# A change to a kernel

A Trainium2 kernel in raw Bass. Each change is traced through the code before it is run; then its result is given, and at the end why.

## The inputs

From the reference program:

~~~python
D_MODEL = 1024
BATCH = 1
SEQ = 512
DEPTH = 2
N_MIXERS = 2
NORM_EPS = 1e-6
MLA_HEADS = 8
MLA_Q_LORA = 384
MLA_KV_LORA = 256
MLA_NOPE = 128
MLA_ROPE = 64
MLA_V = 128
ROPE_THETA = 10000.0
ATTN_QBLOCK = 128
HG_HEADS = 8
HG_DK = D_MODEL // HG_HEADS
HG_DV = D_MODEL // HG_HEADS
HG_CHUNK = 64
PEER_HEADS = 8
PEER_NKEYS = 128
PEER_EXPERTS = PEER_NKEYS * PEER_NKEYS
PEER_QDIM = 256
PEER_HALF = PEER_QDIM // 2
PEER_TOPK = 16
PEER_TBLOCK = 128
kernel_name = 'hybrid_mla_hgrn2_peer'
_drawn_inputs = setup_inputs
def setup_inputs(seed: int = 0) -> dict:
    key = jax.random.key(seed)
    ks = jax.random.split(key, 20)
    n_a = (DEPTH + N_MIXERS - 1) // N_MIXERS
    n_b = DEPTH // N_MIXERS
    F = HG_HEADS * HG_DK
    E = HG_HEADS * HG_DV
    def nrm(k, shape, scale):
        return jax.random.normal(k, shape, jnp.float32) * scale
    def gain(k, shape):
        return 1.0 + 0.02 * jax.random.normal(k, shape, jnp.float32)
    return {
        'x': nrm(ks[0], (BATCH, SEQ, D_MODEL), 1.0),
        'positions': jnp.broadcast_to(jnp.arange(SEQ, dtype=jnp.int32), (BATCH, SEQ)),
        'ln_mix': gain(ks[1], (DEPTH, D_MODEL)),
        'ln_ffn': gain(ks[2], (DEPTH, D_MODEL)),
        'ln_final': gain(ks[3], (D_MODEL,)),
        'mla_w_in': nrm(ks[4], (n_a, D_MODEL, MLA_Q_LORA + MLA_KV_LORA + MLA_ROPE), D_MODEL ** -0.5),
        'mla_q_norm': gain(ks[5], (n_a, MLA_Q_LORA)),
        'mla_w_q_up': nrm(ks[6], (n_a, MLA_Q_LORA, MLA_HEADS * (MLA_NOPE + MLA_ROPE)), MLA_Q_LORA ** -0.5),
        'mla_kv_norm': gain(ks[7], (n_a, MLA_KV_LORA)),
        'mla_w_kv_up': nrm(ks[8], (n_a, MLA_KV_LORA, MLA_HEADS * (MLA_NOPE + MLA_V)), MLA_KV_LORA ** -0.5),
        'mla_w_out': nrm(ks[9], (n_a, MLA_HEADS * MLA_V, D_MODEL), (MLA_HEADS * MLA_V) ** -0.5),
        'hg_w_in': nrm(ks[10], (n_b, D_MODEL, 2 * F + 2 * E), D_MODEL ** -0.5),
        'hg_lb': nrm(ks[11], (DEPTH, F), 0.5),
        'hg_out_norm': gain(ks[12], (n_b, E)),
        'hg_w_out': nrm(ks[13], (n_b, E, D_MODEL), E ** -0.5),
        'peer_w_q': nrm(ks[14], (DEPTH, D_MODEL, PEER_HEADS * PEER_QDIM), D_MODEL ** -0.5),
        'peer_sub_keys': nrm(ks[15], (DEPTH, PEER_HEADS, 2, PEER_NKEYS, PEER_HALF), PEER_HALF ** -0.5),
        'peer_u': nrm(ks[16], (DEPTH, PEER_EXPERTS, D_MODEL), D_MODEL ** -0.5),
        'peer_v': nrm(ks[17], (DEPTH, PEER_EXPERTS, D_MODEL), (PEER_HEADS * PEER_TOPK) ** -0.5),
    }
def setup_inputs(seed=0):
    import zlib
    import numpy as np
    out = dict(_drawn_inputs(seed))
    spreads = {}
    factors = {'ln_mix': 3.158,
     'ln_ffn': 41.147,
     'ln_final': 9.027,
     'mla_q_norm': 8.0,
     'mla_kv_norm': 8.0,
     'hg_out_norm': 18.052}
    for name, (base, spread) in spreads.items():
        noise = np.random.default_rng([zlib.crc32(name.encode()), seed]).standard_normal(out[name].shape)
        drawn = base * np.exp(spread * noise) if base else spread * noise
        out[name] = __import__('jax').numpy.asarray(drawn.astype(out[name].dtype))
    for name, factor in factors.items():
        out[name] = (out[name] * factor).astype(out[name].dtype)
    return out
~~~

## The kernel

This version passes the check below. Parts that the changes do not touch are left out, as marked.

~~~python
from contextlib import ExitStack
import numpy as np
import concourse.bass as bass
from concourse import mybir
ALU = mybir.AluOpType
ACT = mybir.ActivationFunctionType
AX = mybir.AxisListType
F32 = mybir.dt.float32
F32R = mybir.dt.float32r
BF16 = mybir.dt.bfloat16
F16 = mybir.dt.float16
I32 = mybir.dt.int32
U32 = mybir.dt.uint32
P = 128
SEQ, DM = 512, 1024
TT = SEQ // P
KC = DM // P
HEADS = 8
EPS = 1e-6
Q_LORA, KV_LORA, NOPE, ROPE = 384, 256, 128, 64
QC, VC = Q_LORA // P, KV_LORA // P
ATT_SCALE = float(NOPE + ROPE) ** -0.5
THETA = 10000.0
NKEYS, TOPK = 128, 16
HK = HEADS * TOPK
LEVELS = 7
LOWEST = -3.0e38
# ... lines 28 to 33 left out
RING = 4
# ... lines 35 to 46 left out
BASE, N_TILES = {}, 0
for _name, _n in STREAM:
    BASE[_name] = N_TILES
# ... lines 50 to 60 left out
class Banks:
    def __init__(self):
        self.bank, self.before, self.ready, self.frees = {}, {}, {}, {}
        self.signals = 0
        self.count = {"act": 0, "dve": 0, "exp": 0, "state": 0, "kd": 0, "sum": 0}
        self.turn, self.last = {}, {}
    def add(self, key, frees, tile=None, banks=tuple(range(8))):
        n = self.turn.get(banks, 0)
        self.turn[banks] = n + 1
        bank = self.bank[key] = banks[n % len(banks)]
        self.before[key] = self.last.get(bank)
        self.last[bank] = key
        if tile is None:
            self.signals += 1
            self.ready[key] = ("ps_ready", self.signals)
        else:
            self.ready[key] = ("tile_used", tile + 1)
        self.count[frees] += 1
        self.frees[key] = (frees, self.count[frees])
# ... lines 80 to 95 left out
def plan():
    b = Banks()
    def norm(k):
        for c in range(KC):
            b.add(("xT", k, c), "dve")
    def eight(name, last_tile, frees):
        for n in range(8):
# ... lines 103 to 111 stand in the diff
    for m in range(8):
        end = 2 * m + 1
        b.add(("k_up", m), "act", BASE["k_up"] + end // 8 if end % 8 == 7 else None)
    eight("v_up", BASE["v_up"] + VC - 1, "act")
    for n in range(4 * HEADS + 2):
        if n < 4 * HEADS:
            b.add(("s", n), "exp", None, (0, 1, 2))
        if n >= 2:
            b.add(("pT", n - 2), "act", None, (3, 4, 5))
            if n % 4 == 1:
                b.add(("o", (n - 2) // 4), "dve", None, (6, 7))
# ... lines 123 to 149 left out
def model(nc, x, pos, consts, masks, gains, fgain, mla_t, hg_t, pq_t, keys_t, u_t, v_t, out):
    jobs = plan()
    ctx = ExitStack()
    with ctx:
# ... lines 154 to 156 left out
        def sem(name):
            if name not in sems:
                sems[name] = ctx.enter_context(nc.semaphore(name))
            return sems[name]
# ... lines 161 to 168 left out
        resid = sb("resid", [P, TT, DM])
# ... lines 170 to 173 left out
        stat = sb("stat", [P, 16])
# ... lines 175 to 184 left out
        def cut(offset, *shape):
            n = int(np.prod(shape))
            ap = arena[:, offset:offset + n]
            if len(shape) == 1:
                return ap
            names = "abcd"[:len(shape)]
            return ap.rearrange(f"p ({' '.join(names)}) -> p {' '.join(names)}", **dict(zip(names, shape)))
        zT = cut(0, 7, SEQ)
        cosT, sinT = cut(3584, SEQ), cut(4096, SEQ)
        tmp = cut(4608, 4, SEQ)
        qn, kn = cut(6656, HEADS, SEQ), cut(10752, HEADS, SEQ)
        qr, kr = cut(14848, 4, SEQ), cut(16896, SEQ)
# ... lines 197 to 203 stand in the diff
        gate_ld = cut(4096, 2, SEQ, GF)
        scores = cut(4096, TT, 16, NKEYS)
        val = cut(12288, 16, TOPK)
        ixu = cut(12544, 16, TOPK).bitcast(U32)
# ... lines 208 to 231 left out
        lbt = cut(R0 + 5504, 4, KC)
        final_gain = cut(0, DM)
        final = cut(1024, TT, DM)
        ps_ready, tile_used = sem("ps_ready"), sem("tile_used")
# ... lines 236 to 241 stand in the diff
        gate_loaded = [sem(f"gate_loaded{n}") for n in range(2)]
        gelu_done = sem("gelu_done")
        gate_moved = sem("gate_moved")
        gates_made = sem("gates_made")
        onehots = sem("onehots")
        def PSb(key):
            return PS[:, jobs.bank[key], :]
        def ready(eng, key):
            name, count = jobs.ready[key]
            eng.wait_ge(sem(name), count)
        def free(ins, key):
            return ins.then_inc(freed[jobs.frees[key][0]], 1)
        def was_freed(eng, key):
            frees, count = jobs.frees[key]
            eng.wait_ge(freed[frees], count)
        blocks = {
            "z": mla_t, "pq0": pq_t[0], "u0": u_t[0], "v0": v_t[0], "hg_q": hg_t, "pq1": pq_t[1],
            "u1": u_t[1], "v1": v_t[1],
# ... lines 260 to 262 left out
        def _(sp):
            def load_tile(n, src, slot):
                if not isinstance(n, int) or n >= RING:
                    sp.wait_ge(lo_ready, n - (RING - 1))
                sp.dma_start(w_raw[:, slot, :], src).then_inc(landed[slot], 16)
            def load_range(name, count, first=0):
# ... lines 269 to 286 stand in the diff
                                 act_st[:, j, :]).then_inc(act_stored[j], 16)
                def store_gates(turn, b):
                    groups = HALF_TOK // 4
                    sp.wait_ge(gate_moved, turn * (2 * groups) + (b + 1) * groups + SEQ // 4 * layer + 2)
                    sp.dma_start(
# ... lines 292 to 322 left out
                for j in range(H_SLOTS):
                    sp.wait_ge(act_stored[j], 16 * TURNS * (layer + 1))
                for b in range(2):
                    sp.wait_ge(gate_stored[b], 16 * (TURNS - ROUTED_TURN) * (layer + 1))
                def v_turn(i, first):
                    for j in range(UNROLL):
                        if not (first and j < RING):
                            load_v(i * UNROLL + j, j)
                        if j % GF == 0:
                            b = j // GF
                            if not first:
                                sp.wait_ge(sem("product_made"), i * UNROLL + (j - GF + NKEYS * layer))
# ... lines 335 to 337 left out
                        if not first:
                            sp.wait_ge(sem("product_made"), i * UNROLL + (j - UNROLL + 1 + NKEYS * layer))
# ... lines 340 to 347 left out
            sp.wait_ge(sem("final_free"), 1)
            sp.dma_start(final_gain, fgain.partition_broadcast(P)).then_inc(sem("fgain_in"), 16)
            for t in range(TT):
                sp.wait_ge(sem("final_made"), t + 1)
                sp.dma_start(out[t * P:(t + 1) * P, :], final[:, t, :]).then_inc(sem("out_done"), 16)
            sp.wait_ge(sem("out_done"), 16 * TT)
        @block.gpsimd
        def _(pool):
            def low(n, slot):
                pool.wait_ge(hi_ready, n + 1)
                pool.tensor_tensor(w_lo[:, slot, :], w_raw[:, slot, :], f32(w_hi[:, slot, :]),
                                   ALU.subtract).then_inc(lo_ready, 1)
# ... lines 360 to 365 left out
        def _(act):
            step = [0]
            def chain(ins):
                step[0] += 1
                ins.then_inc(sem("act_step"), 1)
                act.wait_ge(sem("act_step"), step[0])
            def high(n, slot, lap):
                act.wait_ge(landed[slot], lap * 16 + 16)
                if not isinstance(n, int) or n >= RING:
                    act.wait_ge(tile_used, n - (RING - 1))
                act.activation(w_hi[:, slot, :], w_raw[:, slot, :], ACT.Copy).then_inc(hi_ready, 1)
            def next_high(n):
# ... lines 378 to 417 stand in the diff
            for m in range(16):
                if m < 8:
                    ready(act, ("q_up", m))
                    free(act.activation(qn[:, m, :], PSb(("q_up", m)), ACT.Copy), ("q_up", m))
                for b in range(3 * m, 3 * m + 3):
                    if b % 8 == 7:
                        next_high(BASE["q_up"] + b // 8)
            for m in range(8):
                ready(act, ("k_up", m))
# ... lines 427 to 435 left out
            def exponent(n):
                w = (n % 4 + 1) * P
                act.wait_ge(sem("bias"), n + 1)
                free(act.activation(prob[:, n % 2, 0:w], PSb(("s", n))[:, 0:w], ACT.Exp,
                                    bias=stat[:, 12 + n % 2:13 + n % 2], scale=ATT_SCALE,
                                    accum_out=stat[:, 14 + n % 2:15 + n % 2]), ("s", n))
            for n in range(2):
                exponent(n)
            for n in range(4 * HEADS):
                h, qt = n // 4, n % 4
                ready(act, ("pT", n))
                if qt == 0 and h >= 2:
                    ready(act, ("o", h - 2))
                free(act.activation(pT[:, h % 2, 0:qt + 1, qt * P:(qt + 1) * P],
                                    PSb(("pT", n))[:, 0:(qt + 1) * P].rearrange("p (j q) -> p j q", q=P),
                                    ACT.Copy), ("pT", n))
                if n + 2 < 4 * HEADS:
                    exponent(n + 2)
                if n >= 6 and (n - 6) % 4 == 0 or n == 4 * HEADS - 1:
# ... lines 455 to 468 stand in the diff
                        ready(act, (f"sc{layer}", n - 2))
                    free(act.activation(qT[:, n % 2, :], PSb((f"pq{layer}", n)), ACT.Copy),
                         (f"pq{layer}", n))
                    next_high(bq + n)
# ... lines 473 to 480 left out
                def move_gates(turn, q):
# ... lines 482 to 485 left out
                    act.activation(
                        gate_st[:, b].rearrange("p g t f -> p t g f")[:, 4 * k:4 * k + 4],
                        PS[:, 4 + q % 2, :].rearrange("p (t g f) -> p t g f", t=4, f=GF),
                        ACT.Copy, scale=1.0 / GATE_UNIT).then_inc(gate_moved, 1)
# ... lines 490 to 504 left out
                def product_high(c, j):
                    act.wait_ge(sem("product_made"), c + (NKEYS * layer + 1))
# ... lines 507 to 512 left out
                def v_turn(i, n):
                    for j in range(n):
                        high(i * UNROLL + (bv + j + RING), (bv + j) % RING,
                             i * (UNROLL // RING) + (bv + j + RING) // RING)
                        product_high(i * UNROLL + (j + RING), j)
# ... lines 518 to 527 stand in the diff
                next_high(BASE["hg_q"] + n)
            for n in range(8):
                ready(act, ("hg_f", n))
                ins = free(act.activation(gb[:, n, :], PSb(("hg_f", n)), ACT.Sigmoid), ("hg_f", n))
                next_high(BASE["hg_f"] + n)
            for n in range(8):
                ready(act, ("hg_g", n))
                free(act.activation(gg_[:, n, :], PSb(("hg_g", n)), ACT.Silu), ("hg_g", n))
                next_high(BASE["hg_g"] + n)
# ... lines 537 to 552 left out
            for h in range(HEADS):
# ... lines 554 to 558 left out
                for k in range(8):
# ... lines 560 to 568 left out
                    if k == 2:
                        ready(act, ("kd", h))
# ... lines 571 to 574 left out
            head_out(HEADS - 1)
            for h in range(HEADS):
                was_freed(act, ("hss", h))
                act.activation(gk[:, h, :], gk[:, h, :], ACT.Sqrt).then_inc(sem("head_root"), 1)
# ... lines 579 to 585 stand in the diff
        @block.vector
        def _(dve):
            step = [0]
            def chain(ins):
                step[0] += 1
                ins.then_inc(sem("dve_step"), 1)
# ... lines 592 to 594 left out
            def mean_square(k, t):
                dve.wait_ge(sem("squares"), TT * k + t + 1)
                dve.tensor_scalar(stat[:, 4 + t:5 + t], stat[:, t:t + 1], 1.0 / DM, EPS, ALU.mult, ALU.add)\
                   .then_inc(sem("mean"), 1)
# ... lines 599 to 630 stand in the diff
            chain(dve.tensor_scalar(angle, turns, const[:, C_INV:C_INV + 1], None, ALU.mult))
            for n in range(2):
                r = tmp[:, n, :]
                chain(dve.tensor_scalar(turns, angle, INV_2PI, 0.25 * n, ALU.mult, ALU.add))
                chain(dve.tensor_scalar(turns, turns, ROUNDER, None, ALU.add))
                chain(dve.tensor_scalar(turns, turns, ROUNDER, None, ALU.subtract))
                chain(dve.scalar_tensor_tensor(r, turns, -TWO_PI[0], angle, ALU.mult, ALU.add))
                chain(dve.scalar_tensor_tensor(r, turns, -TWO_PI[1], r, ALU.mult, ALU.add))
                chain(dve.scalar_tensor_tensor(r, turns, -TWO_PI[2], r, ALU.mult, ALU.add))
                if n == 1:
                    chain(dve.tensor_scalar(r, r, 0.5 * np.pi, None, ALU.add))
# ... lines 642 to 648 stand in the diff
                    return
                free(dve.tensor_tensor(tmp[:, 2, :], swapped, sinT, ALU.mult), key)
                was_freed(dve, key)
                chain(dve.tensor_tensor(dst, dst, tmp[:, 2, :], ALU.add))
            for m in range(5):
                was_freed(dve, ("z", m))
                dve.tensor_tensor(qn[:, m, :], zT[:, m, :], zT[:, m, :], ALU.mult)\
# ... lines 656 to 664 stand in the diff
                     ("zss", n))
                was_freed(dve, ("zss", n))
                dve.sem_inc(sem("latent_mean"), 1)
            for n in range(2):
                dve.wait_ge(sem("latent_root"), n + 1)
                chain(dve.reciprocal(tmp[:, n, :], tmp[:, n, :]))
            for m in range(5):
                g = G_AT["q"] + m if m < QC else G_AT["kv"] + m - QC
# ... lines 673 to 682 stand in the diff
            was_freed(dve, ("q_up", 11))
            for j in range(4):
                ready(dve, ("q_up", 12 + j))
                rotate(qr[:, j, :], None, PSb(("q_up", 12 + j)), ("q_up", 12 + j))
            dve.sem_inc(sem("rotated"), 1)
            def row_max(n):
                qt = n % 4
                s = PSb(("s", n))
                ready(dve, ("s", n))
# ... lines 692 to 695 left out
                dve.tensor_scalar(stat[:, 12 + n % 2:13 + n % 2], stat[:, 4 + n % 2:5 + n % 2],
                                  -ATT_SCALE, None, ALU.mult).then_inc(sem("bias"), 1)
            for n in range(2):
                row_max(n)
            for n in range(4 * HEADS):
                w = (n % 4 + 1) * P
                was_freed(dve, ("s", n))
                chain(dve.reciprocal(stat[:, 6 + n % 2:7 + n % 2], stat[:, 14 + n % 2:15 + n % 2]))
                dve.tensor_scalar(prob[:, n % 2, 0:w], prob[:, n % 2, 0:w], stat[:, 6 + n % 2:7 + n % 2],
                                  None, ALU.mult).then_inc(sem("prob"), 1)
# ... lines 706 to 708 left out
                    h = (n - 7) // 4
                    dve.wait_ge(sem("o_high"), h + 1)
                    free(dve.tensor_tensor(x_lo[:, h, :], PSb(("o", h)), f32(x_hi[:, h, :]), ALU.subtract),
                         ("o", h))
# ... lines 713 to 719 stand in the diff
                    for g in range(groups):
                        ins = dve.max(values(g)[:, part], source(g))
                    chain(ins)
                    for g in range(groups):
                        ins = dve.max_index(places(g)[:, part], values(g)[:, part], source(g))
                    if half == 0:
                        for g in range(groups):
                            ins = dve.match_replace(source(g), values(g)[:, part], source(g), LOWEST)
                    chain(ins)
            def route(layer, t):
# ... lines 730 to 741 left out
                for s in range(2):
                    chain(dve.tensor_tensor(hot, wide(halff[:, s, :], [P, HK, TOPK], 2),
                                            wide(iota[:, 0:TOPK], [P, HK, TOPK], 1), ALU.is_equal))
                    chain(dve.tensor_tensor(picked.rearrange("p (h k) a -> p h k a", h=HEADS), cand,
                                            wide(i4[:, :, s], full, 2), ALU.mult))
                    chain(dve.tensor_reduce(ids[:, s, t, :], picked, AX.X, ALU.add))
                chain(dve.tensor_copy(gsum[:, 0:HEADS], top[:, t, :, 0]))
                dve.tensor_tensor(top[:, t], top[:, t], wide(gsum[:, 0:HEADS], [P, HEADS, TOPK], 2),
# ... lines 750 to 756 stand in the diff
                                         .rearrange("p (t k) -> p t k", t=TT)), (f"sc{layer}", n))
                was_freed(dve, (f"sc{layer}", 15))
                for t in range(TT):
                    route(layer, t)
                dve.wait_ge(sem("top_less_max"), TT * (layer + 1))
                dve.sem_inc(sem("routed"), 1)
                dve.wait_ge(sem("top_exp"), layer + 1)
                flat = top.rearrange("p t h k -> p (t h) k")
                chain(dve.tensor_reduce(gsum, flat, AX.X, ALU.add))
# ... lines 766 to 776 left out
                dve.sem_inc(sem("routeT"), 1)
                with dve.Fori(0, TURNS - ROUTED_TURN) as i:
                    dve.tensor_copy(window, routeT[:, :, bass.ds(i * TOK, TOK)]).then_inc(sem("window"), 1)
                    dve.wait_ge(sem("window"), i + ((TURNS - ROUTED_TURN) * layer + 1))
                    for k in range(TOK):
# ... lines 782 to 785 left out
                        for w in range(2):
                            ins = dve.tensor_scalar(onehot2[:, k % 8, w, :], iota16, window[:, 1, k:k + 1],
                                                    window[:, 2 + w, k:k + 1], ALU.is_equal, ALU.mult)
                        if k % 4 == 3:
                            ins.then_inc(onehots, 1)
                    dve.wait_ge(onehots, i * (TOK // 4) + (TOK // 4 + SEQ // 4 * layer))
                def make_product(i, j):
# ... lines 793 to 796 left out
                    if not isinstance(i, int) or j >= RING:
                        dve.wait_ge(sem("product_low"), i * UNROLL + (j - RING + 1 + NKEYS * layer))
                    dve.tensor_tensor(product[:, j % RING, :], act_st[:, j, :], gate_ld[:, b, :, j % GF],
                                      ALU.mult).then_inc(sem("product_made"), 1)
                def product_low(c, j):
                    dve.wait_ge(sem("product_high"), c + (NKEYS * layer + 1))
# ... lines 803 to 806 left out
                    make_product(0, j)
                    product_low(j - 1, j - 1)
                with dve.Fori(1, TURNS) as i:
                    for j in range(UNROLL):
# ... lines 811 to 819 stand in the diff
            both = gain[:, G_AT["lb0"]:G_AT["lb0"] + 2 * KC].rearrange("p (s k) -> p s k", s=2)
            dve.tensor_tensor(lbt[:, 0:2, :], both, wide(lbt[:, 2, :], [P, 2, KC], 1), ALU.subtract)\
               .then_inc(sem("bound_less_max"), 1)
            dve.wait_ge(sem("bound_exp"), 1)
            chain(dve.tensor_tensor(lbt[:, 2, :], lbt[:, 0, :], lbt[:, 1, :], ALU.add))
            chain(dve.reciprocal(lbt[:, 2, :], lbt[:, 2, :]))
            chain(dve.tensor_tensor(lbt[:, 0:2, :], lbt[:, 0:2, :], wide(lbt[:, 2, :], [P, 2, KC], 1), ALU.mult))
            chain(dve.tensor_tensor(lbt[:, 1, :], lbt[:, 0, :], lbt[:, 1, :], ALU.add))
            chain(dve.tensor_tensor(lbt[:, 1, :], lbt[:, 1, :], lbt[:, 0, :], ALU.subtract))
            chain(dve.tensor_scalar(lbt[:, 3, :], lbt[:, 1, :], -1.0, 1.0, ALU.mult, ALU.add))
# ... lines 830 to 844 left out
            def take_diff(n):
# ... lines 846 to 852 left out
                if k == 0:
                    b4 = chunked(gb[:, h, :])
                    ins = dve.tensor_tensor(chunked(d), b4[:, :, P - 1:P].broadcast_to([P, TT, P]), b4,
                                            ALU.subtract)
                else:
                    m = P >> k
                    bb = gb[:, h, :].rearrange("p (b m) -> p b m", m=2 * m)
                    ins = dve.tensor_tensor(d.rearrange("p (b m) -> p b m", m=2 * m), bb,
                                            bb[:, :, m - 1:m].broadcast_to([P, SEQ // (2 * m), 2 * m]),
                                            ALU.subtract)
                ins.then_inc(sem("level_diff"), 1)
            def scale_level(n):
# ... lines 865 to 867 left out
                if k == 0:
                    dve.tensor_tensor(kdec, gk[:, h, :], d, ALU.mult).then_inc(sem("k_decayed"), 1)
# ... lines 870 to 875 left out
                for half, src in enumerate((gk, gq)):
                    ins = dve.tensor_tensor(halves(xx[:, x % 2, :])[:, :, half],
                                            halves(src[:, h, :])[:, :, half], halves(d)[:, :, half], ALU.mult)
                ins.then_inc(sem("level_x"), 1)
# ... lines 880 to 887 left out
            def states(h):
# ... lines 889 to 893 left out
                for c in (1, 2):
                    ins = dve.scalar_tensor_tensor(state[:, c, :], state[:, c - 1, :],
# ... lines 896 to 898 left out
            def head_square(h):
                was_freed(dve, ("ho", h))
                dve.tensor_tensor(gk[:, h, :], gq[:, h, :], gq[:, h, :], ALU.mult).then_inc(sem("head_sq"), 1)
# ... lines 902 to 915 left out
            for n in range(8 * HEADS):
# ... lines 917 to 929 left out
                if k == 7:
                    dve.wait_ge(sem("level_x"), (h + 1) * LEVELS)
                    dve.tensor_tensor(gq[:, h, :], gq[:, h, :], e_all[:, h % 2, :], ALU.mult)\
# ... lines 933 to 937 left out
            for h in range(HEADS):
                dve.wait_ge(sem("head_root"), h + 1)
                chain(dve.reciprocal(gk[:, h, :], gk[:, h, :]))
                dve.tensor_tensor(gq[:, h, :], gq[:, h, :], gk[:, h, :], ALU.mult).then_inc(sem("gated"), 1)
# ... lines 942 to 957 stand in the diff
                if jobs.before[key] is not None:
                    was_freed(pe, jobs.before[key])
            def end(mm, key):
                mm.then_inc(sem(jobs.ready[key][0]), 1)
            def three(ps, wh, wl, xh, xl, start, stop):
# ... lines 963 to 980 stand in the diff
                for kc in range(kcs):
                    tile = BASE[name] + kc
                    pe.wait_ge(lo_ready, tile + 1)
                    x_wait(kc)
                    rows(lambda n: PSb((name, n)), tile % RING, x_at + kc, kc == 0, kc == kcs - 1,
                         (lambda mm, n: end(mm, (name, n))) if kc == kcs - 1 else None)
            def rows(bank, slot, xc, start, stop, signal):
                for n in range(8):
                    t, w = slice(n // 2 * P, n // 2 * P + P), slice(n % 2 * 512, n % 2 * 512 + 512)
                    mm = three(bank(n), x_hi[:, xc, t], x_lo[:, xc, t], w_hi[:, slot, w],
# ... lines 991 to 995 left out
            def norm(k):
                for t in range(TT):
                    pe.wait_ge(sem("scaled"), TT * k + t + 1)
                    for c in range(KC):
                        if t == 0:
                            begin(("xT", k, c))
                        mm = pe.transpose(PSb(("xT", k, c))[:, t * P:(t + 1) * P],
# ... lines 1003 to 1019 stand in the diff
                    for kc in range(kcs):
# ... lines 1021 to 1026 stand in the diff
                                   x_hi[:, x_at + kc, :], x_lo[:, x_at + kc, :], kc == 0, kc == kcs - 1)
                        if b % 8 == 7 and kc < kcs - 1:
# ... lines 1029 to 1034 stand in the diff
            was_freed(pe, ("v_up", 7))
            for n in range(4 * HEADS + 2):
                if n < 4 * HEADS:
                    h, qt = n // 4, n % 4
                    w, q, part = (qt + 1) * P, slice(qt * P, qt * P + P), slice(h % 2 * 64, h % 2 * 64 + 64)
                    begin(("s", n))
                    s = PSb(("s", n))[:, 0:w]
                    pe.matmul(s, qn[:, h, q], kn[:, h, 0:w], start=True, stop=False)
                    end(pe.matmul(s, qr[part, h // 2, q], kr[part, 0:w], start=False, stop=True), ("s", n))
                if n >= 2:
# ... lines 1045 to 1052 left out
                    if qt == 3:
# ... lines 1054 to 1058 left out
                        end(mm, ("o", h))
            token_major("mla_out", 8, 0, lambda kc: was_freed(pe, ("o", kc)))
            def experts(layer):
                bu, bv, bq = BASE[f"u{layer}"], BASE[f"v{layer}"], BASE[f"pq{layer}"]
                if layer == 0:
                    pe.sem_inc(gates_made, 2)
                norm(2 * layer + 1)
                pe.wait_ge(sem("keys_in"), 16 * (layer + 1))
                for n in range(17):
                    if n < 16:
# ... lines 1069 to 1075 stand in the diff
                        was_freed(pe, (f"pq{layer}", n - 1))
                        for t in range(TT):
                            mm = pe.matmul(PSb(key)[:, t * P:(t + 1) * P], qT[:, (n - 1) % 2, t * P:(t + 1) * P],
                                           keysT[:, n - 1, :], start=True, stop=True)
                        end(mm, key)
                was_freed(pe, (f"sc{layer}", 15))
                def u_tile(i, j):
                    c = i * UNROLL + j
                    pe.wait_ge(lo_ready, c + (bu + 1))
                    pe.wait_ge(gelu_done, c + (NKEYS * layer + 1))
                    across(PS[:, j % 4, :], (bu + j) % RING).then_inc(tile_used, 1)
# ... lines 1087 to 1110 left out
                pe.wait_ge(gelu_done, NKEYS * (layer + 1) + 4)
                pe.wait_ge(gate_moved, SEQ // 4 * (layer + 1) + 2)
                def v_tile(i, j, start=False, signal=None):
                    c = i * UNROLL + j
                    pe.wait_ge(lo_ready, c + (bv + 1))
                    pe.wait_ge(sem("product_low"), c + (NKEYS * layer + 1))
                    rows(lambda n: PSb((f"v{layer}", n)), (bv + j) % RING, j % RING, start,
                         signal is not None, signal)
# ... lines 1119 to 1121 left out
                    for j in range(UNROLL):
                        v_tile(i, j)
                for j in range(UNROLL):
                    v_tile(TURNS - 1, j, signal=(lambda mm, n: end(mm, (f"v{layer}", n)))
# ... lines 1126 to 1134 stand in the diff
                if what == "kd":
                    begin(("kd", h))
                    pe.wait_ge(sem("k_decayed"), h + 1)
                    for c in range(TT):
                        mm = pe.transpose(PSb(("kd", h))[:, c * P:(c + 1) * P], kdec[:, c * P:(c + 1) * P],
                                          ident)
                    end(mm, ("kd", h))
                elif what == "a":
                    begin(("a", h, p))
# ... lines 1144 to 1180 left out
            token_major("hg_out", 8, 0, lambda kc: pe.wait_ge(sem("gated_low"), kc + 1))
# ... lines 1182 to 1211 left out
def kernel(**inputs):
# ... lines 1213 to 1221 left out
    q_up = a["mla_w_q_up"][0].reshape(Q_LORA, HEADS, NOPE + ROPE)
# ... lines 1223 to 1252 left out
~~~

## The check

Each version is built for the chip and then run in the instruction-level simulator with its race detector on. The run must end, and the outputs must be finite and agree with the reference within bounds. A version can fail by a data race, a semaphore race, a deadlock, NaN or inf, wrong values, a read of memory that it has not written, or a refusal by the build. The simulator fills memory that was never written with NaN and refuses most reads of bytes that still belong to an earlier tile.

## Change 1, to the kernel above

~~~diff
--- before.py
+++ after.py
@@ -103,9 +103,10 @@
             b.add((name, n), frees, last_tile if n == 7 else None)
     norm(0)
     for m in range(7):
+        if m == 6:
+            b.add(("zss", 0), "dve")
+            b.add(("zss", 1), "dve")
         b.add(("z", m), "dve" if m >= 5 else "act", BASE["z"] + m)
-    b.add(("zss", 0), "dve")
-    b.add(("zss", 1), "dve")
     for m in range(16):
         end = 3 * m + 2
         b.add(("q_up", m), "act" if m < 8 else "dve", BASE["q_up"] + end // 8 if end % 8 == 7 else None)
@@ -197,7 +198,7 @@
         vtok = cut(17408, TT, DM)
         pT = cut(21504, 2, TT, SEQ)
         prob = cut(0, 2, SEQ)
-        posi = cut(21504, SEQ).bitcast(I32)
+        posi = tmp[:, 1, :].bitcast(I32)
         scaled = cut(21504, TT, DM)
         act_st = cut(0, H_SLOTS, SEQ)
         gate_st = cut(4096, 2, GG, HALF_TOK, GF)
@@ -236,6 +237,7 @@
         freed = {who: sem(f"{who}_freed") for who in ("act", "dve", "exp", "state", "kd", "sum")}
         hi_ready, lo_ready = sem("hi_ready"), sem("lo_ready")
         landed = [sem(f"landed{n}") for n in range(RING)]
+        x_in = [sem(f"x_in{t}") for t in range(TT)]
         act_stored = [sem(f"act_stored{n}") for n in range(H_SLOTS)]
         act_loaded = [sem(f"act_loaded{n}") for n in range(H_SLOTS)]
         gate_stored = [sem(f"gate_stored{n}") for n in range(2)]
@@ -269,18 +271,21 @@
                 tiles = blocks[name]
                 for k in range(first, first + count):
                     load_tile(BASE[name] + k, tiles[k], (BASE[name] + k) % RING)
-            sp.dma_start(resid[:, :, :], x.rearrange("(t p) d -> p t d", p=P)).then_inc(sem("x_in"), 16)
+            for t in range(TT):
+                sp.dma_start(resid[:, t, :], x[t * P:(t + 1) * P, :]).then_inc(x_in[t], 16)
             sp.dma_start(const[:, :], consts).then_inc(sem("const_in"), 16)
             sp.dma_start(gain[:, :], gains).then_inc(sem("gain_in"), 16)
+            load_range("z", 2)
+            sp.dma_start(posi, pos.partition_broadcast(P)).then_inc(sem("pos_in"), 16)
+            load_range("z", 23, 2)
             sp.dma_start(mask_bits[:, :], masks).then_inc(sem("mask_in"), 16)
-            sp.dma_start(posi, pos.partition_broadcast(P)).then_inc(sem("pos_in"), 16)
-            load_range("z", 25)
             def experts(layer):
                 u, v = blocks[f"u{layer}"], blocks[f"v{layer}"]
                 bu, bv = BASE[f"u{layer}"], BASE[f"v{layer}"]
+                load_range(f"pq{layer}", RING)
                 was_freed(sp, ("mla_out", 7) if layer == 0 else ("hg_out", 7))
                 sp.dma_start(keysT, keys_t[layer]).then_inc(sem("keys_in"), 16)
-                load_range(f"pq{layer}", 16)
+                load_range(f"pq{layer}", 16 - RING, RING)
                 def store_act(c, j):
                     sp.wait_ge(gelu_done, c + (NKEYS * layer + 4 + 1))
                     sp.dma_start(acts_dram[bass.ds(c, 1)].rearrange("a p n -> (a p) n"),
@@ -378,40 +383,46 @@
                 if n + RING < N_TILES:
                     high(n + RING, n % RING, (n + RING) // RING)
             def rstd_of_resid(k):
+                for t in range(TT + 1):
+                    if t < TT:
+                        if k >= 1:
+                            act.wait_ge(sem("resid_done"), TT * (k - 1) + t + 1)
+                        else:
+                            act.wait_ge(x_in[t], 16)
+                        act.activation(scaled[:, t, :], resid[:, t, :], ACT.Square,
+                                       accum_out=stat[:, t:t + 1]).then_inc(sem("squares"), 1)
+                    if t >= 1:
+                        act.wait_ge(sem("mean"), TT * k + t)
+                        act.activation(stat[:, 7 + t:8 + t], stat[:, 3 + t:4 + t], ACT.Sqrt)\
+                           .then_inc(sem("root"), 1)
+            def norm(k, last_tile=None):
+                rstd_of_resid(k)
                 if k == 0:
-                    act.wait_ge(sem("x_in"), 16)
-                for t in range(TT):
-                    if k >= 1:
-                        act.wait_ge(sem("resid_done"), TT * (k - 1) + t + 1)
-                    act.activation(scaled[:, t, :], resid[:, t, :], ACT.Square,
-                                   accum_out=stat[:, t:t + 1]).then_inc(sem("squares"), 1)
-                for t in range(TT):
-                    act.wait_ge(sem("mean"), TT * k + t + 1)
-                    act.activation(stat[:, 8 + t:9 + t], stat[:, 4 + t:5 + t], ACT.Sqrt)\
-                       .then_inc(sem("root"), 1)
-            def norm(k):
-                rstd_of_resid(k)
+                    for n in range(RING):
+                        high(n, n, 0)
+                    act.wait_ge(sem("gain_in"), 16)
+                else:
+                    next_high(last_tile)
                 for c in range(KC):
                     g = G_AT[["mix0", "ffn0", "mix1", "ffn1"][k]] + c
                     ready(act, ("xT", k, c))
                     act.activation(x_hi[:, c, :], PSb(("xT", k, c)), ACT.Copy,
                                    scale=gain[:, g:g + 1]).then_inc(sem("x_high"), 1)
-            for n in range(RING):
-                high(n, n, 0)
-            act.wait_ge(sem("gain_in"), 16)
+            norm(0)
             for n in range(2):
                 act.wait_ge(sem("angle"), n + 1)
                 act.activation([sinT, cosT][n], tmp[:, n, :], ACT.Sin).then_inc(sem("sines"), 1)
-            act.wait_ge(sem("pos_read"), 1)
-            norm(0)
             for m in range(7):
                 if m < 5:
                     ready(act, ("z", m))
                     free(act.activation(zT[:, m, :], PSb(("z", m)), ACT.Copy), ("z", m))
                 next_high(BASE["z"] + m)
-            for n in range(2):
-                act.wait_ge(sem("latent_mean"), n + 1)
-                act.activation(tmp[:, n, :], tmp[:, n, :], ACT.Sqrt).then_inc(sem("latent_root"), 1)
+                if m == 5:
+                    for n in range(2):
+                        act.wait_ge(sem("latent_mean"), n + 1)
+                        act.activation(tmp[:, n, :], tmp[:, n, :], ACT.Sqrt)\
+                           .then_inc(sem("latent_root"), 1)
+            ready(act, ("z", 6))
             for m in range(5):
                 act.wait_ge(sem("latent"), m + 1)
                 act.activation(x_hi[:, m, :], zT[:, m, :], ACT.Copy).then_inc(sem("latent_high"), 1)
@@ -455,14 +466,14 @@
                     for hh in ([(n - 6) // 4] if n < 4 * HEADS - 1 else [HEADS - 1]):
                         ready(act, ("o", hh))
                         act.activation(x_hi[:, hh, :], PSb(("o", hh)), ACT.Copy).then_inc(sem("o_high"), 1)
-            for n in range(8):
+            for n in range(7):
                 next_high(BASE["mla_out"] + n)
             def experts(layer):
                 bu, bv, bq = BASE[f"u{layer}"], BASE[f"v{layer}"], BASE[f"pq{layer}"]
                 if layer == 0:
                     act.sem_inc(gelu_done, 4)
                     act.sem_inc(gate_moved, 2)
-                norm(2 * layer + 1)
+                norm(2 * layer + 1, bq - 1)
                 for n in range(16):
                     ready(act, (f"pq{layer}", n))
                     if n >= 2:
@@ -518,10 +529,10 @@
                 with act.Fori(0, TURNS - 1) as i:
                     v_turn(i, UNROLL)
                 v_turn(TURNS - 1, RING)
-                for c in range(NKEYS - RING, NKEYS):
+                for c in range(NKEYS - RING, NKEYS - 1):
                     next_high(bv + c)
             experts(0)
-            norm(2)
+            norm(2, BASE["v0"] + NKEYS - 1)
             for n in range(8):
                 ready(act, ("hg_q", n))
                 free(act.activation(gq[:, n, :], PSb(("hg_q", n)), ACT.Silu), ("hg_q", n))
@@ -579,7 +590,7 @@
             for h in range(HEADS):
                 act.wait_ge(sem("gated"), h + 1)
                 act.activation(x_hi[:, h, :], gq[:, h, :], ACT.Copy).then_inc(sem("gated_high"), 1)
-            for n in range(8):
+            for n in range(7):
                 next_high(BASE["hg_out"] + n)
             experts(1)
             rstd_of_resid(4)
@@ -599,32 +610,36 @@
             def reciprocal_root(k, t):
                 dve.wait_ge(sem("root"), TT * k + t + 1)
                 chain(dve.reciprocal(stat[:, t:t + 1], stat[:, 8 + t:9 + t]))
-            def norm(k):
-                if k == 0:
-                    dve.wait_ge(sem("x_in"), 16)
-                for t in range(TT):
-                    mean_square(k, t)
-                for t in range(TT):
-                    reciprocal_root(k, t)
-                    ins = dve.tensor_scalar(scaled[:, t, :], resid[:, t, :], stat[:, t:t + 1], None, ALU.mult)
-                    ins.then_inc(sem("scaled"), 1)
+            def scale_rows(k, t):
+                reciprocal_root(k, t)
+                dve.tensor_scalar(scaled[:, t, :], resid[:, t, :], stat[:, t:t + 1], None, ALU.mult)\
+                   .then_inc(sem("scaled"), 1)
+            def norm(k, name=None, scale=scale_rows):
+                for t in range(TT + 2):
+                    if name is not None and t < TT:
+                        add_to_resid(name, t)
+                    if 1 <= t <= TT:
+                        mean_square(k, t - 1)
+                    if t >= 2:
+                        scale(k, t - 2)
+                if scale is not scale_rows:
+                    return
                 for c in range(KC):
                     g = G_AT[["mix0", "ffn0", "mix1", "ffn1"][k]] + c
                     dve.wait_ge(sem("x_high"), KC * k + c + 1)
                     free(dve.scalar_tensor_tensor(x_lo[:, c, :], PSb(("xT", k, c)), gain[:, g:g + 1],
                                                   f32(x_hi[:, c, :]), ALU.mult, ALU.subtract),
                          ("xT", k, c))
-            def add_to_resid(name, k):
-                for n in range(8):
-                    part = resid[:, n // 2, (n % 2) * 512:(n % 2) * 512 + 512]
+            def add_to_resid(name, t):
+                for n in (2 * t, 2 * t + 1):
+                    part = resid[:, t, (n % 2) * 512:(n % 2) * 512 + 512]
                     ready(dve, (name, n))
                     free(dve.tensor_tensor(part, part, PSb((name, n)), ALU.add), (name, n))
-                    if n % 2 == 1:
-                        was_freed(dve, (name, n))
-                        dve.sem_inc(sem("resid_done"), 1)
+                was_freed(dve, (name, 2 * t + 1))
+                dve.sem_inc(sem("resid_done"), 1)
+            norm(0)
             dve.wait_ge(sem("pos_in"), 16)
             dve.wait_ge(sem("const_in"), 16)
-            dve.wait_ge(sem("gain_in"), 16)
             angle, turns = tmp[:, 2, :], tmp[:, 3, :]
             dve.tensor_copy(turns, posi).then_inc(sem("pos_read"), 1)
             dve.wait_ge(sem("pos_read"), 1)
@@ -642,7 +657,6 @@
                 dve.tensor_scalar(r, r, PI_BELOW, -PI_BELOW, ALU.min, ALU.max).then_inc(sem("angle"), 1)
             dve.wait_ge(sem("sines"), 2)
             chain(dve.tensor_scalar(sinT, sinT, const[:, C_SGN:C_SGN + 1], None, ALU.mult))
-            norm(0)
             def rotate(dst, raw, swapped, key):
                 if raw is not None:
                     chain(dve.tensor_tensor(dst, raw, cosT, ALU.mult))
@@ -656,9 +670,6 @@
                    .then_inc(sem("latent_sq"), 1)
             ready(dve, ("z", 5))
             free(dve.tensor_tensor(kr, PSb(("z", 5)), cosT, ALU.mult), ("z", 5))
-            was_freed(dve, ("z", 5))
-            ready(dve, ("z", 6))
-            rotate(kr, None, PSb(("z", 6)), ("z", 6))
             for n, width in enumerate((Q_LORA, KV_LORA)):
                 ready(dve, ("zss", n))
                 free(dve.tensor_scalar(tmp[:, n, :], PSb(("zss", n)), 1.0 / width, EPS, ALU.mult, ALU.add),
@@ -673,10 +684,13 @@
                 dve.scalar_tensor_tensor(zT[:, m, :], zT[:, m, :], gain[:, g:g + 1],
                                          tmp[:, 0 if m < QC else 1, :], ALU.mult, ALU.mult)\
                    .then_inc(sem("latent"), 1)
+            ready(dve, ("z", 6))
             for m in range(5):
                 dve.wait_ge(sem("latent_high"), m + 1)
                 dve.tensor_tensor(x_lo[:, m, :], zT[:, m, :], f32(x_hi[:, m, :]), ALU.subtract)\
                    .then_inc(sem("latent_low"), 1)
+            was_freed(dve, ("z", 5))
+            rotate(kr, None, PSb(("z", 6)), ("z", 6))
             for j in range(4):
                 ready(dve, ("q_up", 8 + j))
                 free(dve.tensor_tensor(qr[:, j, :], PSb(("q_up", 8 + j)), cosT, ALU.mult), ("q_up", 8 + j))
@@ -713,7 +727,6 @@
             h = HEADS - 1
             dve.wait_ge(sem("o_high"), h + 1)
             free(dve.tensor_tensor(x_lo[:, h, :], PSb(("o", h)), f32(x_hi[:, h, :]), ALU.subtract), ("o", h))
-            add_to_resid("mla_out", 1)
             def sixteen(values, places, source, groups):
                 for half in range(2):
                     part = slice(8 * half, 8 * half + 8)
@@ -750,7 +763,7 @@
                                   ALU.subtract).then_inc(sem("top_less_max"), 1)
             def experts(layer):
                 bv = BASE[f"v{layer}"]
-                norm(2 * layer + 1)
+                norm(2 * layer + 1, "mla_out" if layer == 0 else "hg_out")
                 for n in range(16):
                     ready(dve, (f"sc{layer}", n))
                     free(dve.tensor_copy(scores[:, :, n, :], PSb((f"sc{layer}", n))
@@ -811,9 +824,8 @@
                         make_product(i, j)
                         product_low(i * UNROLL + (j - 1), (j - 1) % UNROLL)
                 product_low(NKEYS - 1, UNROLL - 1)
-                add_to_resid(f"v{layer}", 2 * layer + 2)
             experts(0)
-            norm(2)
+            norm(2, "v0")
             dve.tensor_tensor(lbt[:, 2, :], gain[:, G_AT["lb0"]:G_AT["lb0"] + KC],
                               gain[:, G_AT["lb1"]:G_AT["lb1"] + KC], ALU.max).then_inc(sem("bound"), 1)
             dve.wait_ge(sem("bound"), 1)
@@ -942,16 +954,16 @@
                 if h >= 1:
                     gated_low(h - 1)
             gated_low(HEADS - 1)
-            add_to_resid("hg_out", 3)
             experts(1)
+            dve.wait_ge(sem("product_made"), 2 * NKEYS)
             dve.sem_inc(sem("final_free"), 1)
-            for t in range(TT):
-                mean_square(4, t)
-            dve.wait_ge(sem("fgain_in"), 16)
-            for t in range(TT):
-                reciprocal_root(4, t)
+            def scale_final(k, t):
+                if t == 0:
+                    dve.wait_ge(sem("fgain_in"), 16)
+                reciprocal_root(k, t)
                 dve.scalar_tensor_tensor(final[:, t, :], resid[:, t, :], stat[:, t:t + 1], final_gain,
                                          ALU.mult, ALU.mult).then_inc(sem("final_made"), 1)
+            norm(4, "v1", scale_final)
         @block.tensor
         def _(pe):
             def begin(key):
@@ -963,18 +975,19 @@
                 pe.matmul(ps, wh, xh, start=start, stop=False)
                 pe.matmul(ps, wh, xl, start=False, stop=False)
                 return pe.matmul(ps, wl, xh, start=False, stop=stop)
-            def across(ps, slot):
+            def across(ps, slot, normed=None):
                 for kc in range(KC):
+                    if normed is not None:
+                        was_freed(pe, ("xT", normed, kc))
                     w = slice(kc * P, (kc + 1) * P)
                     mm = three(ps, w_hi[:, slot, w], w_lo[:, slot, w], x_hi[:, kc, :], x_lo[:, kc, :],
                                kc == 0, kc == KC - 1)
                 return mm
-            def projection(name, count):
-                for m in range(count):
-                    n = BASE[name] + m
-                    pe.wait_ge(lo_ready, n + 1)
-                    begin((name, m))
-                    end(across(PSb((name, m)), n % RING), (name, m))
+            def projection(name, m, normed=None):
+                n = BASE[name] + m
+                pe.wait_ge(lo_ready, n + 1)
+                begin((name, m))
+                end(across(PSb((name, m)), n % RING, normed if m == 0 else None), (name, m))
             def token_major(name, kcs, x_at, x_wait):
                 for n in range(8):
                     begin((name, n))
@@ -1003,17 +1016,17 @@
                                           scaled[:, t, c * P:(c + 1) * P], ident)
                         if t == TT - 1:
                             end(mm, ("xT", k, c))
-                was_freed(pe, ("xT", k, KC - 1))
             pe.wait_ge(sem("const_in"), 16)
             norm(0)
-            projection("z", 7)
+            for k in range(6):
+                projection("z", k, 0)
             for n, ms in enumerate((range(0, QC), range(QC, QC + VC))):
                 begin(("zss", n))
                 for m in ms:
                     pe.wait_ge(sem("latent_sq"), m + 1)
                     mm = pe.matmul(PSb(("zss", n)), ones, qn[:, m, :], start=m == ms[0], stop=m == ms[-1])
                 end(mm, ("zss", n))
-            pe.wait_ge(sem("latent_low"), 5)
+            projection("z", 6)
             def blocks_of(name, count, kcs, x_at):
                 for m in range(count):
                     begin((name, m))
@@ -1021,6 +1034,8 @@
                         b = kcs * m + kc
                         n = BASE[name] + b // 8
                         w = slice(b % 8 * P, b % 8 * P + P)
+                        if name == "q_up" and m == 0:
+                            pe.wait_ge(sem("latent_low"), kc + 1)
                         if b % 8 == 0:
                             pe.wait_ge(lo_ready, n + 1)
                         mm = three(PSb((name, m)), w_hi[:, n % RING, w], w_lo[:, n % RING, w],
@@ -1029,6 +1044,7 @@
                             mm.then_inc(tile_used, 1)
                     end(mm, (name, m))
             blocks_of("q_up", 16, QC, 0)
+            pe.wait_ge(sem("latent_low"), QC + VC)
             blocks_of("k_up", 8, VC, QC)
             token_major("v_up", VC, QC, lambda kc: None)
             pe.wait_ge(sem("rotated"), 1)
@@ -1069,7 +1085,7 @@
                         key = (f"pq{layer}", n)
                         pe.wait_ge(lo_ready, bq + n + 1)
                         begin(key)
-                        end(across(PSb(key), (bq + n) % RING), key)
+                        end(across(PSb(key), (bq + n) % RING, 2 * layer + 1 if n == 0 else None), key)
                     if n >= 1:
                         key = (f"sc{layer}", n - 1)
                         begin(key)
@@ -1126,9 +1142,9 @@
                            if j == UNROLL - 1 else None)
             experts(0)
             norm(2)
-            projection("hg_q", 8)
-            projection("hg_f", 8)
-            projection("hg_g", 8)
+            for name in ("hg_q", "hg_f", "hg_g"):
+                for m in range(8):
+                    projection(name, m, 2 if name == "hg_q" else None)
             token_major("hg_i", 8, 0, lambda kc: None)
             was_freed(pe, ("hg_i", 7))
             for what, h, p in recurrence():
~~~

### Trace

1. Hunks in order.
- plan: `("zss",0)` and `("zss",1)` are added before `("z",6)`.
- `posi` moves from arena 21504 to `tmp[:, 1, :]` (5120..5632).
- `x_in` becomes four semaphores.
- SP: x goes in four DMAs; `pos` follows two z tiles, masks follow all 25; four pq tiles go before the keys wait.
- ACT: Square and Sqrt are interleaved. The first highs and `gain_in` move into `norm(0)`, and the last high of mla_out, v0 and hg_out moves into the norm. Sines follow `norm(0)`, the latent roots move to m==5, and `ready(z,6)` is new.
- DVE: adds, means and scaling are staggered. `norm(0)` goes before the angles, the z6 rotation after `latent_low`, `final_free` after a `product_made` wait, and the final scaling runs through `norm`.
- PE: `xT` waits are per kc, `projection` takes one m, z6 follows zss, and `latent_low` waits are split.

2. Banks. xT takes 0..7, z0..z5 take 0..5, zss0 6, zss1 7, z6 0, q_up0 1. `before` of zss0 is xT6, of z6 is z0 (freed by ACT), and of q_up7 (bank 0) is z6. PE issues z0..z5, zss0, zss1, z6, which is the plan order, so `ps_ready` counts fit. z6 is ready at `tile_used` 7, its projection's own increment. DVE frees are xT 1..8, z5 9, zss 10 and 11, z6 12. DVE code frees z5, zss0, zss1, then z6 in `rotate`, then q_up8. The counts agree.

3. Can the late z6 free block PE? q_up7 needs DVE free 12. DVE reaches it after `latent_low` 5, which needs `latent_high` 5, `latent`, and the roots. None of these needs q_up. ACT at m==5 has issued high(9), which waits `tile_used` 6 (z5). It then waits `latent_mean`, which needs zss, issued by PE before z6. Tile 6 became high at `next_high(2)`, so PE's z6 has `lo_ready` 7 without ACT passing m==5. No cycle is present.

4. Does a latent write hit x_hi or x_lo while z6 reads them? z6 reads all eight chunks. ACT has `ready(act, ("z", 6))` before its x_hi writes, and DVE has `ready(dve, ("z", 6))` before x_lo. Both wait `tile_used` 7, attached to z6's last matmul, and matmuls complete in order. q_up0 waits `latent_low` kc+1 for kc 0, 1, 2, and `blocks_of` with x_at 0 reads only chunks 0..2. k_up reads chunks 3 and 4 after `latent_low` 5. The x_hi side is covered because each `latent_low` follows `latent_high`.

5. kr: DVE writes it from z5, then `was_freed(dve, ("z", 5))` comes before `rotate`. `tmp[:, 2, :]` is by then only scratch, its product is waited through the z6 free, and `chain` waits the add. `sem("rotated")` still comes after it.

6. `posi` in `tmp[:, 1, :]`: who else touches 5120..5632? DVE copies it to `turns` (tmp 3) after `pos_in`, waits `pos_read`, and first writes tmp 1 at n=1. The zss result goes to tmp 0 and 1 after `sines` 2. `scaled` is 21504..25600, so ACT's dropped `pos_read` wait protected an overlap that is gone. The int32 view has the same width.

7. Startup. DVE no longer waits `x_in`; it reads resid[t] after `squares`, whose Square followed `wait_ge(x_in[t], 16)`. Each row has its own semaphore and one DMA, so 16 means landed. DVE's dropped `gain_in` wait: its first gain read follows `x_high` 1, and ACT waited `gain_in` before that. `norm(0)` on DVE reads no const.

8. Highs before x_high in `norm(0)`: high(3) needs tile 3, which SP loads without a `lo_ready` wait, after pos. PE's transposes need only scaled and const. ACT Sin then waits for DVE's angles, which come after DVE `norm(0)`; that needs `x_high` 8, already issued by ACT. This is acyclic.

9. Masks last: is SP held until attention? Tile bases are z 0, q_up 7, k_up 13, v_up 15, mla_out 17 (25 in all). Tile 24 waits `lo_ready` 21, i.e. tile 20 low. high(20) comes from `next_high(16)`, v_up's last, waiting `tile_used` 17. Only `next_high(17)` onward sits after the attention loop. The v_up code and the `mask_in` wait are in omitted lines; on the printed ones the mask arrives without attention.

10. pq loads: tile 28 waits `lo_ready` 25. ACT now does highs 21..27 in `range(7)`, then high(28) as `next_high(bq - 1)` after `rstd_of_resid(1)`. high(28) waits landed lap 7 and `tile_used` 25. SP issues tile 28 before the keys wait, and low(24) follows high(24), so it is available. Tile 29 after the keys waits `lo_ready` 26, available. Layer 1 is the same with hg_out. For `norm(2)`, the loop stops at 126 and high(v0+131) comes in the norm; no tile is skipped or doubled. For v1 the missing 127 was a no-op past `N_TILES`.

11. Staggered norm. DVE at k=1: add0; add1, mean0; add2, mean1, scale0; add3, mean2, scale1; mean3, scale2; scale3. ACT: Sq0; Sq1, Sqrt0; Sq2, Sqrt1; Sq3, Sqrt2; Sqrt3. scale0 needs root 5, after Sq1 (resid_done 2) and mean 5, both earlier on DVE. At the last trip, scale3 needs Sqrt3, which needs mean3, already issued. Columns: `stat[:, 7 + t]` and `stat[:, 3 + t]` with t from 1 give 8..11 and 4..7, as DVE uses them.

12. RAW on resid: the add pair is followed by `was_freed(dve, (name, 2 * t + 1))` before `resid_done`, so scaling reads landed data. PE's first xT begins need all eight bank frees; DVE's add3 does not wait for PE's transposes, so there is no cycle. All adds are freed before the xT frees, as planned.

13. Does scaled row 0 clobber anything newly? ACT's Square already writes that row after the same `resid_done`, and DVE's scaling waits for it.

14. PE without the xT-7 wait: the next reader is z0, pq0/pq1 n=0, or hg_q m=0, each passing `normed`; `was_freed(pe, ("xT", normed, kc))` covers both x_lo and, through `x_high`, x_hi. All eight are waited in that first tile, so later tiles are safe.

15. `final_free` early: final_gain is arena 0..1024, the first two act_st slots. Only products read the reloaded slots, and `wait_ge(sem("product_made"), 2 * NKEYS)` waits for all 256 to complete. `final` (1024..5120) reaches into gate_ld, but it is written after v1 rows 0 and 1 are added. `fgain_in` is waited at t==0, and SP's wait for it depends only on `final_free`. Squares count 16+t+1 and resid_done 12+t+1 fit the fourth add. `norm` returns before the xT part.

16. Weighing: no fault was found in counts, order or space. The riskiest new access is the latent write to x_hi/x_lo against z6's reads, closed by the two `ready(..., ("z", 6))` lines. Residual doubt sits in the omitted mask and v_up lines. The forecast is a pass.

Verdict before the run: it passes the check (chance of passing: 88 in 100).

### Result

The version passed the check.

## Why change 1 passed

A near version deadlocked:

~~~text
DeadlockException: Deadlock detected!
simulate(): machine quiescent with 9 timeline(s) still parked — deadlock:
  Core 0: DVE waits for ACT, ACT waits for SP, SP waits for DVE.
  The program has branches, so an instruction said to be still to come may never run.
  Core 0: DVE is stuck at I-4336 (TensorScalarPtr, kernel.py:605): squares (Sem152) is 4 and must be >= 5. ACT I-1934 (Activation, kernel.py:391) would add 1, but comes 10 instructions after I-1920, where ACT is stuck; 15 more instructions would add to it.
[cut]
~~~

From that version to this one (the hunks that bear on the fault; 6 others are left out):

~~~diff
--- before.py
+++ after.py
@@ -283,7 +283,8 @@
                 u, v = blocks[f"u{layer}"], blocks[f"v{layer}"]
                 bu, bv = BASE[f"u{layer}"], BASE[f"v{layer}"]
+                load_range(f"pq{layer}", RING)
                 was_freed(sp, ("mla_out", 7) if layer == 0 else ("hg_out", 7))
                 sp.dma_start(keysT, keys_t[layer]).then_inc(sem("keys_in"), 16)
-                load_range(f"pq{layer}", 16)
+                load_range(f"pq{layer}", 16 - RING, RING)
                 def store_act(c, j):
                     sp.wait_ge(gelu_done, c + (NKEYS * layer + 4 + 1))
~~~

The riskiest place is the ring of weight tiles around the staggered norm. On DVE, `norm(1, "mla_out")` issues add0, add1, then `mean_square(1, 0)`, which needs `squares` 5. `("mla_out", 7)` is freed only in add3, two trips later.

In the near version SP placed `was_freed(sp, ("mla_out", 7) ...)` before every pq0 tile, 25 to 40. ACT's `for n in range(8)` loop ran high(21) to high(28) before `norm(1)`. From high(25) on, each waits `landed` for a pq0 tile. The message shows this ring: DVE waits at `squares` 4 for 5, ACT waits for SP, and SP waits for DVE. That ACT is stuck at high(25) is likely, since the message does not name its semaphore.

`load_range(f"pq{layer}", RING)` before the `was_freed` breaks the ring. Tile 28's load needs only `lo_ready` 25, so ACT's highs do not depend on the eighth add. This line also precedes the layer 1 wait on `("hg_out", 7)`, which has the same shape.

Moving high(28) behind the squares, through `next_high(last_tile)`, lets the squares start without waiting `tile_used` 25. On the printed lines the early load alone breaks the ring; that version is not run. The rule comes from the code's waits and the message. The original kernel escaped because all eight adds preceded the first mean.

On a chip. No chip run of this version is shown, and a pass in the simulator leaves that open.

The trace in hindsight. The forecast was right. Step 10 decided it: tile 28 is issued "before the keys wait", with `lo_ready` 25 available. It did not spell out the ring it prevents, in which DVE's first mean precedes the eighth add while ACT's highs 25 to 27 precede the squares. Step 11 ordered ACT and DVE but left SP out. Step 9 rested on left-out `mask_in` and v_up lines, and step 10's no-op at the end of v1 on the unprinted stream list. The run ended correctly, which settles both for the simulator, along with the z6 and `final_free` doubts.

To carry over. When an engine's loop is staggered so that a late release now sits behind a reply from a second engine, check whether that second engine first waits for loads that a third queue issues only after the release.
